# A change to a kernel

A Trainium2 kernel in raw Bass. Each change is traced through the code before it is run; then its result is given, and at the end why.

## The inputs

From the reference program:

~~~python
D_MODEL = 1024
BATCH = 1
SEQ = 256
DEPTH = 2
HEAD_DIM = 64
MOBA_HEADS = 8
MOBA_BLOCK = 256
MOBA_TOPK = 3
SB_HEADS = 8
MLA_HEADS = 8
MLA_Q_LORA = 256
MLA_KV_LORA = 128
MLA_NOPE = 64
MLA_ROPE = 32
MLA_V = 64
MLA_QK = MLA_NOPE + MLA_ROPE
ROPE_THETA = 500000.0
PARTIAL_ROT = HEAD_DIM // 4
Q_BLOCK = 128
D_FF = 2816
N_BRANCH = 3
BRANCH_W = 512
N_SUB = 3
EPS = 1e-6
MOBA_W = MOBA_HEADS * HEAD_DIM
SB_W = SB_HEADS * HEAD_DIM
SPLIT_1 = 3 * MOBA_W
SPLIT_2 = SPLIT_1 + 3 * SB_W
SPLIT_3 = SPLIT_2 + MLA_Q_LORA
SPLIT_4 = SPLIT_3 + MLA_KV_LORA
SPLIT_5 = SPLIT_4 + MLA_ROPE
N_IN = SPLIT_5 + N_BRANCH * D_MODEL
ROPE_THETA_2 = 10000.0
NORM_EPS = 1e-6
BIG = 1e9
NSA_HEADS = 8
NSA_KV_GROUPS = 2
NSA_HEADS_PER_GROUP = NSA_HEADS // NSA_KV_GROUPS
CMP_BLOCK = 32
CMP_STRIDE = 16
CMP_HIDDEN = 256
SLC_BLOCK = 64
SLC_TOPK = 16
WINDOW = 512
NSA_WIDTH = NSA_HEADS * HEAD_DIM
NSA_KV_WIDTH = NSA_KV_GROUPS * HEAD_DIM
DIFF_HEADS = 4
DIFF_QK_WIDTH = DIFF_HEADS * 2 * HEAD_DIM
def setup_inputs(seed=0):
    out = dict(first_inputs(seed))
    for name, value in second_inputs(seed + 1).items():
        if name != "x":
            out[name + "_2"] = value
    return out
def setup_inputs(seed=0):
    import zlib
    import numpy as np
    out = dict(_drawn_inputs(seed))
    spreads = {}
    factors = {'mla_q_norm': 4.281,
     'cmp_pos_k_2': 25.289,
     'cmp_k_w2_2': 2.675,
     'cmp_pos_v_2': 5.178,
     'diff_lq1_2': 4.712,
     'diff_lk1_2': 8.0,
     'diff_lq2_2': 3.483,
     'diff_lk2_2': 8.0,
     'diff_subln_2': 4.208,
     'sgu_norm_2': 8.0,
     'b_merge_2': 8.0,
     'sgu_b_2': 3.443,
     'ffn_norm_2': 2.92}
    for name, (base, spread) in spreads.items():
        noise = np.random.default_rng([zlib.crc32(name.encode()), seed]).standard_normal(out[name].shape)
        drawn = base * np.exp(spread * noise) if base else spread * noise
        out[name] = __import__('jax').numpy.asarray(drawn.astype(out[name].dtype))
    for name, factor in factors.items():
        out[name] = (out[name] * factor).astype(out[name].dtype)
    return out
~~~

## The kernel

This version passes the check below. Parts that the changes do not touch are left out, as marked.

~~~python
import math
from collections import Counter
from contextlib import ExitStack, contextmanager
import numpy as np
import concourse.bass as bass
from concourse import mybir
F32 = mybir.dt.float32
F32R = mybir.dt.float32r
I32 = mybir.dt.int32
ALU = mybir.AluOpType
ACT = mybir.ActivationFunctionType
AX = mybir.AxisListType
P = 128
S = 256
D = 1024
KD = D // P
DEPTH = 2
FF = 2816
HD = 64
HEADS = 8
NJ = FF // 256
TW = 2048
RING = 3
# ... lines 24 to 26 left out
MLA_QK = MLA_NOPE + MLA_ROPE
# ... lines 28 to 96 left out
    "tile_used": 75, "ug_ready": 1, "vq_ready": 1, "vr_ready": 1, "vs_ready": 1, "vsum_ready": 1, "wt_ready":
# ... lines 98 to 113 left out
        for turn, per in self.loops:
# ... lines 115 to 117 left out
    def counts(self, name):
        self.n[name] += 1
        return self.sems[name], UNIT.get(name, 1)
    def next(self, name, k=1):
        self.n[name] += k
        return self.sems[name], self.value(name, self.n[name])
    def nth(self, name, n):
        assert n >= 1, (name, n)
        return self.sems[name], self.value(name, n)
    @contextmanager
    def loop(self, count, per):
        before = Counter(self.n)
# ... lines 130 to 138 left out
def build(nc, w, ada, xin, cin, posin, const_in, block1_in, par1_in, block2_in, norms2_in, final_in, out):
    ctx = ExitStack()
    with ctx:
# ... lines 142 to 144 left out
        whi = sb("whi", [RING, TW], F32R)
        wlo = sb("wlo", [RING, TW], F32R)
        x = sb("x", [2, D])
        hx = sb("hx", [2, KD, S], F32R)
        hhi, hlo = hx[:, 0, :, :], hx[:, 1, :, :]
        yhi = sb("yhi", [2, 4, S], F32R)
# ... lines 151 to 157 left out
        set_a = sb("set_a", [20, S])
        set_b = sb("set_b", [12, S])
        bufA = sb("bufA", [2, 384])
        bufB = sb("bufB", [2, 384])
# ... lines 162 to 181 left out
        rsum = sb("rsum", [2, 2])
# ... lines 183 to 190 left out
        ps = ctx.enter_context(nc.psum_tensor("ps", [P, 8, 512], F32))
# ... lines 192 to 194 left out
        def c1(name):
            a, b = BLOCK1[name]
            return blk[:, a:b]
# ... lines 198 to 203 left out
        sq = set_a[:, 0:8, :]
# ... lines 205 to 260 left out
        cq_raw = set_a[:, 12:15, :]
        kr = merged[64:96, 7, :]
        gs = ff[:, :, :]
# ... lines 264 to 281 left out
        od = set_a[:, 8:12, :]
# ... lines 283 to 285 left out
        vg = set_a[:, 4:8, :].rearrange("p (t c) s -> p t (c s)", t=2)
# ... lines 287 to 292 left out
        early = adat[:, :, :].rearrange("p a (c s) -> p (a c) s", s=S)
        late = cact[:, :].rearrange("p (c s) -> p c s", s=S)
        def gates_at(n, half):
            return early[:, 4 * half:4 * half + 4, :] if n == 1 else late if (n, half) == (2, 1) else gs
# ... lines 297 to 303 left out
        class Instance:
            def __init__(self, q, k, units, scale, turns, values, pair_units, rows, double_turn, fused=False,
                         halves=True):
# ... lines 307 to 312 left out
        moba = Instance(q_moba, k_moba, 8, HD ** -0.5, 8, lambda u, kb: head_values(va, u, kb), 2,
                        lambda u: (64 * (u % 2), 64 * (u % 2) + 64), True)
        mla = Instance(q_mla, k_mla, 8, MLA_QK ** -0.5, 8, lambda u, kb: head_values(vm, u, kb), 2,
# ... lines 316 to 318 left out
        nsa = Instance(q_nsa, k_nsa, 16, HD ** -0.5, 16,
                       lambda u, kb: (v_slc, v_win)[nsa_branch(u)][:, kb, 128 + HD * (u // 8):128 + HD * (u // 8) + HD], 4,
                       lambda u: (64 * (u % 2), 64 * (u % 2) + 64), True)
        diff = Instance(q_sb, k_sb, 8, HD ** -0.5, 4, lambda u, kb: vb[:, kb, 128 * u:128 * u + 128], 1,
                        lambda u: (0, 128), False, fused=True)
        @block.sync
        def _(sp):
# ... lines 326 to 348 left out
        def _(pe):
            T = Tally(pe, sems)
            mm = nc.tensor.matmul
            free6 = [None]
            fresh_h = [False]
            def blocks(out_ap, pairs, start=True, stop=True, skip=False):
                last = None
                for i, (sh, sl, mh, ml) in enumerate(pairs):
                    first, end = i == 0, i == len(pairs) - 1
                    mm(out_ap, sh, mh, start=start and first, stop=False, skip_group_check=skip)
                    mm(out_ap, sh, ml, start=False, stop=False, skip_group_check=skip)
                    last = mm(out_ap, sl, mh, start=False, stop=stop and end, skip_group_check=skip)
                return last
            def tile():
                slot = T.n["lo_ready"] % RING
                pe.wait_ge(*T.next("lo_ready"))
                return slot
            def wait_bank6():
                if free6[0]:
                    pe.wait_ge(*T.nth(*free6[0]))
            def open_fill():
                k = T.n["fills"]
                T.n["fills"] += 1
# ... lines 372 to 378 stand in the diff
                        for i in range(chunks):
                            col = k * width + i * P
                            last = blocks(ps[:, bank, i * S:(i + 1) * S],
                                          [(whi[:, slot, col:col + P], wlo[:, slot, col:col + P],
                                            hhi[:, k, :], hlo[:, k, :])],
                                          start=(k == 0 and i == 0), stop=(k == KD - 1), skip=True)
# ... lines 385 to 395 stand in the diff
                                  [(hhi[:, k, t * P:(t + 1) * P], hlo[:, k, t * P:(t + 1) * P],
                                    whi[:, slot, k * S:(k + 1) * S], wlo[:, slot, k * S:(k + 1) * S])
                                   for k in range(KD)])
                return last
            def project(kind):
                slot = tile()
                bank = open_fill()
                last = features(bank, slot) if kind == "features" else tokens(bank, slot)
                last.then_inc(*T.counts("tile_used"))
# ... lines 405 to 436 left out
            def scores(ins, units):
                k = T.n["s_ready"]
                n = len(units)
                if units[0] >= 2:
                    pe.wait_ge(*T.nth("sm_ready", k + n - 2))
                for lo, hi, at in ((0, 128, slice(0, 128)), (128, 256, slice(128, 384))):
                    for i, u in enumerate(units):
                        last = mm(ps[:, (k + i) % 2, at], ins.q(u, lo, hi), ins.k(u, 0, hi), start=True, stop=True)
                        if lo:
                            last.then_inc(*T.counts("s_ready"))
            def turn(ins, u):
                k = T.n["t_ready"]
                pe.wait_ge(*T.next("p_ready"))
                back = 1 if ins.double_turn else 0
                if u > back:
                    pe.wait_ge(*T.nth("pt_ready", k - back))
                bank = 7 if ins.double_turn and u % 2 else 2
                src = bufB[:, 0 if ins.fused else u % 2, :]
                for i in range(3):
                    last = nc.tensor.transpose(ps[:, bank, i * P:(i + 1) * P], src[:, i * P:(i + 1) * P], ident)
                last.then_inc(*T.counts("t_ready"))
# ... lines 458 to 462 left out
            def weigh_whole(ins, u):
                open_pair()
                pe.wait_ge(*T.next("pt_ready"))
                o = ps[:, 3, 0:S]
                pT = bufC[:, u % 2, :]
                mm(o, ins.values(u, 0), pT[:, 0:256], start=True, stop=False, skip_group_check=True)
                mm(o[:, 128:256], ins.values(u, 1), pT[:, 256:384], start=False, stop=True, skip_group_check=True)\
                    .then_inc(*T.counts("o_ready"))
            def weigh(ins, u, ready, before=lambda u: None):
# ... lines 472 to 474 left out
                units = (u, u + 1)
# ... lines 476 to 482 left out
                for i in range(2):
                    mm(o[i], ins.values(units[i], 0), bufC[:, i, 0:256], start=first, stop=False,
                       skip_group_check=True)
                for i in range(2):
# ... lines 487 to 493 stand in the diff
                        elif s % 2 == 0:
                            scores(ins, (s, s + 1))
# ... lines 496 to 508 stand in the diff
            def sticks(beside):
                for s in range(HEADS + 3):
                    if s < HEADS and s % 2 == 0:
# ... lines 512 to 517 left out
                        for i in range(2):
                            mm(ps[:, (k + i) % 2, 256:384], k_sb(s + i, 128, 256), q_sb(s + i, 128, 256),
                               start=True, stop=True).then_inc(*T.counts("z_ready"))
# ... lines 521 to 541 stand in the diff
                if bank == 4:
                    pe.wait_ge(*T.nth("pj_out", T.n["fills"]))
                elif k >= 1:
                    pe.wait_ge(*T.nth("m_free", k))
                for i in range(4):
                    last = blocks(ps[:, bank + i // 2, (i % 2) * S:(i % 2 + 1) * S],
# ... lines 548 to 553 stand in the diff
            def wait_pairs():
                pe.wait_ge(*T.nth("y_ready", T.n["pairs"]))
            def output_projection(gate=None):
# ... lines 557 to 562 left out
                for c_ in range(2):
                    slot = tile()
                    rows(slot, 0, c_, 0)
                    rows(slot, 0, c_, 1).then_inc(*T.counts("tile_used"))
                pe.wait_ge(*T.next("ml_ready"))
                pe.wait_ge(*T.nth("pj_out", T.n["fills"]))
# ... lines 569 to 574 left out
                    rows(slot, 1, c_, 1).then_inc(*T.counts("tile_used"))
# ... lines 576 to 598 left out
                    features_wide(bank, slot).then_inc(*T.counts("tile_used"))
# ... lines 600 to 612 left out
                last.then_inc(*T.counts("tile_used"))
# ... lines 614 to 630 left out
            with T.loop(DEPTH, LAYER1):
# ... lines 632 to 636 left out
                for i in range(4):
                    project("features")
                    if i:
                        pe.wait_ge(*T.nth("pj_out", T.n["fills"] - 1))
                        rotate(c1("perm_moba"), set_a[:, 2 * i - 2:2 * i, :], ps[:, 6, :])
                project("tokens")
                pe.wait_ge(*T.nth("pj_out", T.n["fills"] - 1))
                rotate(c1("perm_moba"), set_a[:, 6:8, :], ps[:, 6, :])
                project("tokens")
# ... lines 646 to 662 stand in the diff
                    if s == 0:
                        slot = tile()
                        bank = open_fill()
                        blocks(ps[0:96, bank, 0:S], [(whi[:, slot, k * 96:(k + 1) * 96],
# ... lines 667 to 672 stand in the diff
                        mm(stat[:, 0, :], c1("inv256"), sq[:, 1, :], start=False, stop=True)
                        mm(stat[:, 1, :], c1("inv128"), sq[:, 2, :], start=True, stop=True)\
# ... lines 675 to 680 left out
                    elif s == 2:
                        slot = tile()
                        wait_h(3)
                        for i in range(4):
# ... lines 685 to 692 left out
                            last.then_inc(*T.counts("tile_used" if i == 3 else "part_ready"))
                        pe.wait_ge(*T.nth("pj_out", T.n["fills"] - 4))
                        rotate(c1("perm_mla")[64:96, 64:128], kr, ps[64:128, 6, 0:S])
                    elif s == 4:
# ... lines 697 to 707 left out
                        for t in range(2):
# ... lines 709 to 711 left out
                            last = blocks(ps[:, bank, :],
                                          [(smallhi[:, 512 + t * P:512 + (t + 1) * P],
# ... lines 714 to 737 stand in the diff
                merge_gate()
# ... lines 739 to 742 left out
            with T.loop(DEPTH, LAYER2) as layer:
# ... lines 744 to 748 left out
                pe.wait_ge(*T.nth("pj_out", T.n["fills"] - 1))
                rotate(c2("perm_half"), set_a[:, 0:2, :], ps[:, 6, :])
                project("features")
                pe.wait_ge(*T.nth("pj_out", T.n["fills"] - 1))
                rotate(c2("perm_half"), set_a[:, 2:4, :], ps[:, 6, :])
                for i in range(2):
                    slot = tile()
                    features(open_fill(), slot, chunks=1).then_inc(*T.counts("part_ready"))
                    tokens(open_fill(), slot).then_inc(*T.counts("tile_used"))
                    pe.wait_ge(*T.nth("pj_out", T.n["fills"] - 1))
                    rotate(c2("perm_half"), set_a[:, 8 + 2 * i:10 + 2 * i, :], ps[:, 6, :])
                slot = tile()
                features(open_fill(), slot, width=128, chunks=1).then_inc(*T.counts("tile_used"))
# ... lines 762 to 779 left out
                        last.then_inc(*T.counts("tile_used"))
# ... lines 781 to 823 left out
                pe.wait_ge(*T.nth("pj_out", T.n["fills"]))
                pe.wait_ge(*T.nth("rope_done", T.n["rot_ready"]))
                def beside_nsa(s):
# ... lines 827 to 829 left out
                    if s in (1, 3):
# ... lines 831 to 837 stand in the diff
                        return None
                    h = nsa_head(u)
                    return lambda o: mm(o, vcm[0:N_CMP, h // 4, :], pcT[:, 2 * h:2 * h + 2, :]
# ... lines 841 to 859 stand in the diff
                    pe.wait_ge(*T.next("sq_ready"))
                    for j in range(2):
# ... lines 862 to 868 stand in the diff
                    for n in range(2):
                        last = mm(ps[:, g // 2, (g % 2) * S + n * P:(g % 2) * S + (n + 1) * P],
# ... lines 871 to 876 stand in the diff
                merge_gate()
# ... lines 878 to 886 left out
        def _(act):
            T = Tally(act, sems)
            A = nc.scalar.activation
            def split_high():
# ... lines 891 to 893 left out
                if k - (RING - 1) >= 1:
                    act.wait_ge(*T.nth("tile_used", k - (RING - 1)))
                A(whi[:, slot, :], raw[:, slot, :], ACT.Copy).then_inc(*T.counts("hi_ready"))
            def split_ahead():
                if T.n["hi_ready"] < T.n["tile_used"] + RING:
                    split_high()
            def tile_done(wait=True):
                split_ahead()
                if wait:
                    act.wait_ge(*T.next("tile_used"))
                else:
                    T.n["tile_used"] += 1
            def taken(rows=P):
                bank = 4 + T.n["pj_out"] % 2
                return ps[0:rows, bank, :]
            def take(dst, scale=1.0, rows=P):
                A(dst, taken(rows).rearrange("p (a s) -> p a s", a=2) if len(dst.shape) == 3 else taken(rows),
                  ACT.Copy, scale=scale).then_inc(*T.counts("pj_out"))
# ... lines 912 to 986 left out
            def pair_taken(dst, n_units):
                T.n["o_ready"] += n_units
                act.wait_ge(*T.nth("o_ready", T.n["o_ready"]))
                A(dst, ps[:, 3, 0:S], ACT.Copy).then_inc(*T.counts("yhi_ready"))
            def exps(ins, u, t0):
                act.wait_ge(*T.next("sm_ready"))
                if u >= 2:
                    act.wait_ge(*T.nth("t_ready", t0 + (u // 2 if ins.fused else u - 1)))
                for i, (a, b) in enumerate(((0, 128), (128, 384))):
                    last = A(bufB[:, u % 2, a:b], bufA[:, u % 2, a:b], ACT.Exp, bias=nmax[:, u % 2, i:i + 1],
                             scale=-1.0, accum_out=esum[:, u % 2, i:i + 1])
                last.then_inc(*T.counts("e_ready"))
            def turned(ins, u, o0):
                act.wait_ge(*T.next("t_ready"))
                if u >= 2:
                    act.wait_ge(*T.nth("o_ready", o0 + u - 1))
                bank = 7 if ins.double_turn and u % 2 else 2
# ... lines 1004 to 1035 stand in the diff
                    if s < HEADS:
                        act.wait_ge(*T.next("zm_ready"))
                        if s >= 2:
                            act.wait_ge(*T.nth("r_ready", r0 + s - 1))
# ... lines 1040 to 1060 left out
            def gate_into(dst, n, half, i, free):
                tile_done()
                act.wait_ge(*T.nth("m_free", T.n["gates"] // 2 + free))
                c0 = n * KD + 4 * half + 2 * i
                bank = taken()
                for j in range(2):
                    last = A(dst[:, 2 * i + j, :], bank[:, j * S:(j + 1) * S], ACT.Tanh, scale=0.5,
                             bias=gate_b[:, c0 + j:c0 + j + 1])
                last.then_inc(*T.counts("pj_out"))
            def merge_step(k, n, half, later=False):
# ... lines 1071 to 1115 left out
                    act.wait_ge(*T.next("tile_used"))
# ... lines 1117 to 1127 left out
                T.n["tile_used"] += 1
# ... lines 1129 to 1145 left out
            with T.loop(DEPTH, LAYER1) as layer:
                sublayer_begin(modf[:, 0, 8:16], modf[:, 0, 0:8])
                with act.If(layer < 1):
                    act.wait_ge(sems["raw_full1"], 16)
                    A(whi[:, 1, :], raw[:, 1, :], ACT.Copy).then_inc(sems["hi_ready"], 1)
# ... lines 1151 to 1154 left out
                    take(set_a[:, 2 * i:2 * i + 2, :])
                for i in range(2):
# ... lines 1157 to 1178 stand in the diff
                        for i in range(3):
                            act.wait_ge(*T.next("t2_ready"))
# ... lines 1181 to 1191 left out
                    elif s == 4:
# ... lines 1193 to 1195 left out
                        act.wait_ge(*T.next("part_ready"))
                        take(vm[:, 0, :])
# ... lines 1198 to 1211 stand in the diff
                sublayer_begin(modf[:, 2, 8:16], modf[:, 2, 0:8])
                ffn(False)
            with T.loop(DEPTH, LAYER2) as layer:
# ... lines 1215 to 1272 left out
                def beside_nsa(s):
                    if s in (1, 3):
                        tile_done()
                        take(vb[:, :, (s // 2) * S:(s // 2 + 1) * S])
# ... lines 1277 to 1295 stand in the diff
                squares(od, 4, None, sq_od)
                act.drain()
# ... lines 1298 to 1306 left out
                A(rsum[:, 0, :], rsum[:, 0, :], ACT.Exp, scale=-0.5).then_inc(*T.counts("vr_ready"))
# ... lines 1308 to 1333 left out
        def _(v):
            T = Tally(v, sems)
            tt, ts, stt = nc.vector.tensor_tensor, nc.vector.tensor_scalar, nc.vector.scalar_tensor_tensor
# ... lines 1337 to 1348 left out
            def tile_done(wait=True):
                if T.n["lo_ready"] < T.n["tile_used"] + RING:
                    split_low()
                if wait:
                    v.wait_ge(*T.next("tile_used"))
                else:
                    T.n["tile_used"] += 1
# ... lines 1356 to 1446 left out
            def masks(ins, u, e0):
                bank = T.n["s_ready"] % 2
                v.wait_ge(*T.next("s_ready"))
                if u >= 2:
                    v.wait_ge(*T.nth("e_ready", e0 + u - 1))
                apart()
                for i, (a, b, m) in enumerate(((0, 128, c("negmask")[:, 128:256]), (128, 384, c("negmask")))):
                    last = nc.vector.tensor_tensor_reduce(bufA[:, u % 2, a:b], ps[:, bank, a:b], m, -ins.scale, 3e38,
                                                          ALU.add, ALU.min, nmax[:, u % 2, i:i + 1])
                last.then_inc(*T.counts("sm_ready"))
            def norms(ins, u, factor):
# ... lines 1458 to 1475 left out
            def pair_low(n, pair):
                v.wait_ge(*T.next("yhi_ready"))
                tt(ylo[:, n % 2, pair, :], ps[:, 3, 0:S],
# ... lines 1479 to 1498 stand in the diff
                    if 2 <= s <= HEADS + 1:
                        u = s - 2
                        v.wait_ge(*T.next("r_ready"))
                        tt(bufA[:, u % 2, :], bufA[:, u % 2, :], ps[:, 2, 0:384], ALU.add)\
                            .then_inc(*T.counts("arg_ready"))
# ... lines 1504 to 1510 left out
                    if 1 <= s <= HEADS:
                        u = s - 1
                        v.wait_ge(*T.next("l_ready"))
                        stt(out=bufB[:, u % 2, :], in0=bufA[:, u % 2, :], scalar=0.0, in1=bufB[:, u % 2, :],
                            op0=ALU.max, op1=ALU.add).then_inc(*T.counts("sp_ready"))
# ... lines 1516 to 1520 left out
            def merge_step(k, n, half, later=False, at=gs, bank=6):
# ... lines 1522 to 1539 left out
            def last_modulation(i):
                ada_unit(modc[:, 2, i:i + 1])
# ... lines 1542 to 1629 left out
                T.n["tile_used"] += 1
# ... lines 1631 to 1676 left out
            with T.loop(DEPTH, LAYER1) as layer:
# ... lines 1678 to 1691 left out
                tile_done(False)
                rope(set_a[:, 6:8, :], set_a[:, 6:8, :], rot6, over(cos1, 2), over(sin1, 2), rstd[:, :, :])
# ... lines 1694 to 1704 stand in the diff
                def beside_sticks(s):
                    if s == 0:
# ... lines 1707 to 1712 stand in the diff
                            stt(out=set_a[:, 4 + i, :], in0=cq_raw[:, i, :], scalar=g, in1=rstd[:, i // 2, :],
# ... lines 1714 to 1739 left out
                    if s < 8:
# ... lines 1741 to 1752 stand in the diff
                ffn(ada_units=2, ada_if=layer < DEPTH - 1, after=lambda: (gate_of(2, 0.5), new_gate()))
# ... lines 1754 to 1756 left out
            with T.loop(DEPTH, LAYER2) as layer:
# ... lines 1758 to 1822 left out
                tt(l30, l30, over(c("cmask01"), HEADS), ALU.mult).then_inc(*T.counts("cp_ready"))
                tile_done(False)
                T.n["pj_out"] += 1
                def beside_nsa(s):
# ... lines 1827 to 1859 stand in the diff
                               in1=yhi[:, 1, i, :].bitcast(F32), op0=ALU.mult, op1=ALU.subtract)
                last.then_inc(*T.counts("ol_ready"))
# ... lines 1862 to 1895 left out
        def _(g):
# ... lines 1897 to 1941 left out
    half = HD // 2
# ... lines 1943 to 2006 left out
    def merge(gates, g0, branch, n_, halves=(0, 1)):
        for half in halves:
# ... lines 2009 to 2027 left out
        last = inp["mix_w_branch"][l, 2]
# ... lines 2029 to 2051 left out
        for half in range(2):
# ... lines 2053 to 2113 left out
~~~

## The check

Each version is built for the chip and then run in the instruction-level simulator with its race detector on. The run must end, and the outputs must be finite and agree with the reference within bounds. A version can fail by a data race, a semaphore race, a deadlock, NaN or inf, wrong values, a read of memory that it has not written, or a refusal by the build. The simulator fills memory that was never written with NaN and refuses most reads of bytes that still belong to an earlier tile.

## Change 1, to the kernel above

~~~diff
--- before.py
+++ after.py
@@ -372,7 +372,7 @@
                 if k >= 2:
                     pe.wait_ge(*T.nth("pj_out", k - 1))
                 return 4 + k % 2
-            def features(bank, slot, width=256, nk=KD, chunks=2):
+            def features(bank, slot, width=256, chunks=2):
                 if fresh_h[0]:
                     for k in range(KD):
                         pe.wait_ge(*T.next("h_ready"))
@@ -385,11 +385,19 @@
                     fresh_h[0] = False
                     return last
                 for i in range(chunks):
-                    last = blocks(ps[:, bank, i * S:(i + 1) * S],
-                                  [(whi[:, slot, k * width + i * P:k * width + (i + 1) * P],
-                                    wlo[:, slot, k * width + i * P:k * width + (i + 1) * P],
-                                    hhi[:, k, :], hlo[:, k, :]) for k in range(nk)])
+                    last = chunk(bank, slot, i, width)
                 return last
+            def chunk(bank, slot, i, width=256):
+                return blocks(ps[:, bank, i * S:(i + 1) * S],
+                              [(whi[:, slot, k * width + i * P:k * width + (i + 1) * P],
+                                wlo[:, slot, k * width + i * P:k * width + (i + 1) * P],
+                                hhi[:, k, :], hlo[:, k, :]) for k in range(KD)])
+            def features_around(between):
+                slot = tile()
+                bank = open_fill()
+                chunk(bank, slot, 0)
+                between()
+                chunk(bank, slot, 1).then_inc(*T.counts("tile_used"))
             def tokens(bank, slot):
                 for t in range(2):
                     last = blocks(ps[:, bank, t * S:(t + 1) * S],
@@ -487,7 +495,7 @@
                     mm(o[i][:, 128:256], ins.values(units[i], 1), bufC[:, i, 256:384], start=False, stop=True,
                        skip_group_check=True).then_inc(*T.counts("o_ready"))
             def attend(ins, beside, before=lambda u: None, first_turn=lambda: None):
-                for s in range(ins.units + (2 if ins.fused else 3)):
+                for s in range(ins.units - 2):
                     if s < ins.units:
                         if not ins.halves:
                             scores(ins, (s,))
@@ -496,13 +504,13 @@
                     if s == 2:
                         first_turn()
                     if not ins.fused:
-                        if 2 <= s <= ins.units + 1:
+                        if s >= 2:
                             turn(ins, s - 2)
                         if s >= 4 and s % 2 == 0:
                             weigh(ins, s - 4, "pt_ready", before)
                     beside(s)
                     if ins.fused:
-                        if 1 <= s <= ins.units and s % 2 == 0:
+                        if s >= 2 and s % 2 == 0:
                             turn(ins, s // 2 - 1)
                         if s >= 3 and s % 2:
                             weigh_whole(ins, s // 2 - 1)
@@ -521,21 +529,22 @@
                     if s >= 4 and s % 2 == 0:
                         weigh(stick, s - 4, "w_ready")
                     beside(s)
-                    if 1 <= s <= HEADS:
-                        u = s - 1
-                        pe.wait_ge(*T.next("sp_ready"))
-                        if u >= 1:
-                            pe.wait_ge(*T.nth("arg_ready", T.n["r_ready"]))
-                        sp_ = bufB[:, u % 2, :]
-                        mm(ps[:, 2, 0:256], c1("neg_lower"), sp_[:, 0:256], start=True, stop=False,
-                           skip_group_check=True)
-                        mm(ps[:, 2, 128:256], c1("neg_ones"), sp_[:, 256:384], start=False, stop=True,
-                           skip_group_check=True)
-                        mm(ps[:, 2, 256:384], c1("neg_lower"), sp_[:, 256:384], start=True, stop=True,
-                           skip_group_check=True).then_inc(*T.counts("r_ready"))
+                    if 1 <= s < HEADS:
+                        sums(s - 1)
+            def sums(u):
+                pe.wait_ge(*T.next("sp_ready"))
+                if u >= 1:
+                    pe.wait_ge(*T.nth("arg_ready", T.n["r_ready"]))
+                sp_ = bufB[:, u % 2, :]
+                mm(ps[:, 2, 0:256], c1("neg_lower"), sp_[:, 0:256], start=True, stop=False,
+                   skip_group_check=True)
+                mm(ps[:, 2, 128:256], c1("neg_ones"), sp_[:, 256:384], start=False, stop=True,
+                   skip_group_check=True)
+                mm(ps[:, 2, 256:384], c1("neg_lower"), sp_[:, 256:384], start=True, stop=True,
+                   skip_group_check=True).then_inc(*T.counts("r_ready"))
             def merge_gate():
                 project("features")
-            def merge_branch(n, bank=6):
+            def merge_branch(n, bank=6, between=lambda: None):
                 slot = tile()
                 k = T.n["merges"]
                 T.n["merges"] += 1
@@ -548,6 +557,8 @@
                                   [(whi[:, slot, kk * 512 + i * P:kk * 512 + (i + 1) * P],
                                     wlo[:, slot, kk * 512 + i * P:kk * 512 + (i + 1) * P],
                                     yhi[:, n % 2, kk, :], ylo[:, n % 2, kk, :]) for kk in range(4)])
+                    if i == 0:
+                        between()
                 last.then_inc(*T.counts("tile_used"))
                 if bank == 6:
                     free6[0] = ("m_free", T.n["merges"])
@@ -646,17 +657,18 @@
                 pe.wait_ge(*T.nth("pj_out", T.n["fills"]))
                 pe.wait_ge(*T.nth("rope_done", T.n["rot_ready"]))
                 def beside_moba(s):
-                    if s < 4:
-                        project("features")
-                    elif s < 6:
-                        project("tokens")
-                    elif s == 6:
-                        project("features")
-                    elif s == 7:
-                        slot = tile()
-                        features(open_fill(), slot, width=128, chunks=1).then_inc(*T.counts("tile_used"))
+                    project("features" if s < 4 else "tokens")
                 attend(moba, beside_moba)
-                pe.wait_ge(*T.nth("pj_out", T.n["fills"]))
+                scores(moba, (6, 7))
+                turn(moba, 4)
+                weigh(moba, 2, "pt_ready")
+                features_around(lambda: turn(moba, 5))
+                slot = tile()
+                features(open_fill(), slot, width=128, chunks=1).then_inc(*T.counts("tile_used"))
+                turn(moba, 6)
+                weigh(moba, 4, "pt_ready")
+                turn(moba, 7)
+                pe.wait_ge(*T.nth("pj_out", T.n["fills"] - 1))
                 def rotate_q(i):
                     rotate(c1("perm_mla")[64:96, 64:128], set_a[64:96, 2 * i:2 * i + 2, :], ps[64:128, 6, :])
                 def beside_sticks(s):
@@ -667,6 +679,7 @@
                                                       wlo[:, slot, k * 96:(k + 1) * 96],
                                                       hhi[:, k, :], hlo[:, k, :]) for k in range(KD)])\
                             .then_inc(*T.counts("tile_used"))
+                        weigh(moba, 6, "pt_ready")
                         wait_bank6()
                         pe.wait_ge(*T.next("sq_ready", 2))
                         mm(stat[:, 0, :], c1("inv256"), sq[:, 0, :], start=True, stop=False)
@@ -714,24 +727,31 @@
                                             smalllo[:, 512 + t * P:512 + (t + 1) * P], wv[0], wv[1])])
                             last.then_inc(*T.counts("tile_used" if t == 1 else "part_ready"))
                             rotate_q(2 + t)
-                    elif s in (5, 8):
-                        if s == 5:
-                            wait_bank6()
+                    elif s == 5:
+                        wait_bank6()
                         merge_branch(0)
+                    elif s == 8:
+                        merge_branch(0, between=lambda: sums(7))
                 sticks(beside_sticks)
-                wait_pairs()
                 pe.wait_ge(*T.nth("pj_out", T.n["fills"]))
                 pe.wait_ge(*T.nth("rope_done", T.n["rot_ready"]))
                 pe.wait_ge(*T.next("kr_ready"))
                 def beside_mla(s):
-                    if s < 6:
-                        if s % 3 == 2:
-                            merge_branch(1)
-                        else:
-                            merge_gate()
-                    elif s in (6, 8):
+                    if s == 2:
+                        wait_pairs()
+                    if s % 3 == 2:
+                        merge_branch(1)
+                    else:
                         merge_gate()
                 attend(mla, beside_mla)
+                scores(mla, (6, 7))
+                turn(mla, 4)
+                weigh(mla, 2, "pt_ready")
+                features_around(lambda: turn(mla, 5))
+                turn(mla, 6)
+                weigh(mla, 4, "pt_ready")
+                features_around(lambda: turn(mla, 7))
+                weigh(mla, 6, "pt_ready")
                 merge_gate()
                 wait_pairs()
                 merge_branch(2)
@@ -831,7 +851,7 @@
                         project("tokens")
                     elif s in (5, 7):
                         project("features")
-                    elif s in (9, 11, 13, 15):
+                    elif s in (9, 11, 13):
                         merge_gate()
                 def compressed(u):
                     if nsa_branch(u):
@@ -841,19 +861,34 @@
                                         .rearrange("p a t -> p (a t)"), start=True, stop=False,
                                         skip_group_check=True)
                 attend(nsa, beside_nsa, compressed, lambda: pe.wait_ge(*T.next("ct_out")))
-                pe.wait_ge(*T.nth("pj_out", T.n["fills"]))
-                wait_pairs()
+                scores(nsa, (14, 15))
+                turn(nsa, 12)
+                weigh(nsa, 10, "pt_ready", compressed)
+                turn(nsa, 13)
+                def behind_13():
+                    turn(nsa, 14)
+                    weigh(nsa, 12, "pt_ready", compressed)
+                features_around(behind_13)
+                turn(nsa, 15)
+                pe.wait_ge(*T.nth("pj_out", T.n["fills"] - 1))
                 pe.wait_ge(*T.nth("rope_done", T.n["rot_ready"]))
                 def beside_diff(s):
                     if s in (0, 2):
                         project("tokens")
-                    elif s in (3, 4, 6, 8):
+                        if s == 0:
+                            weigh(nsa, 14, "pt_ready", compressed)
+                    elif s in (3, 4):
                         merge_gate()
-                    elif s in (5, 9):
-                        if s == 5:
-                            wait_bank6()
+                    elif s == 5:
+                        wait_bank6()
                         merge_branch(0)
                 attend(diff, beside_diff)
+                scores(diff, (6, 7))
+                features_around(lambda: turn(diff, 2))
+                weigh_whole(diff, 2)
+                features_around(lambda: turn(diff, 3))
+                weigh_whole(diff, 3)
+                merge_branch(0)
                 merge_gate()
                 wait_bank6()
                 for i in range(2):
@@ -862,7 +897,6 @@
                         last = mm(ps[:, 6 + i, j * S:(j + 1) * S], c2("inv128"), sq_od[:, 2 * i + j, :],
                                   start=True, stop=True)
                     last.then_inc(*T.counts("stat_ready"))
-                merge_gate()
                 pe.wait_ge(*T.next("vs_ready"))
                 pe.wait_ge(*T.next("wt_ready"))
                 for g in range(4):
@@ -871,6 +905,7 @@
                                   vg[:, n, g * P:(g + 1) * P], c2("sgu_wT")[:, g * P:(g + 1) * P],
                                   start=True, stop=True)
                 last.then_inc(*T.counts("sg_ready"))
+                merge_gate()
                 pe.wait_ge(*T.next("ol_ready"))
                 free6[0] = None
                 merge_branch(1)
@@ -1004,32 +1039,32 @@
                 A(bufC[:, u % 2, :], ps[:, bank, 0:384], ACT.Copy).then_inc(*T.counts("pt_ready"))
             def attend(ins, n, beside):
                 t0, o0 = T.n["t_ready"], T.n["o_ready"]
-                for s in range(ins.units + (2 if ins.fused else 3)):
-                    last = not ins.fused and ins.units - 1 <= s <= ins.units + 1
-                    if last:
-                        turned(ins, s - 2, o0)
+                for s in range(ins.units - 2):
                     split_ahead()
-                    if s < ins.units:
-                        exps(ins, s, t0)
+                    exps(ins, s, t0)
                     if not ins.fused:
-                        if 2 <= s < ins.units - 1:
+                        if s >= 2:
                             turned(ins, s - 2, o0)
                         if s >= 3 and (s - 2) % ins.pair_units == 0:
                             pair_taken(yhi[:, n % 2, (s - 3) // ins.pair_units, :], ins.pair_units)
                     beside(s)
                     if ins.fused:
-                        if 1 <= s <= ins.units and s % 2 == 0:
+                        if s >= 2 and s % 2 == 0:
                             turned(ins, s // 2 - 1, o0)
+                return t0, o0
             def sticks(n, beside):
                 r0, o0 = T.n["r_ready"], T.n["o_ready"]
                 for s in range(HEADS + 3):
-                    split_ahead()
+                    if s < HEADS:
+                        split_ahead()
                     if 2 <= s <= HEADS + 1:
                         u = s - 2
                         act.wait_ge(*T.next("arg_ready"))
                         if u >= 2:
                             act.wait_ge(*T.nth("o_ready", o0 + u - 1))
                         A(bufC[:, u % 2, :], bufA[:, u % 2, :], ACT.Exp).then_inc(*T.counts("w_ready"))
+                    if s >= HEADS:
+                        split_ahead()
                     latent = s in (2, 4)
                     if latent:
                         beside(s)
@@ -1157,22 +1192,28 @@
                     tile_done()
                     take(va[:, :, i * S:(i + 1) * S])
                 def beside_moba(s):
-                    if s >= 8:
-                        return
                     tile_done()
                     if s < 4:
                         take(set_b[:, 2 * s:2 * s + 2, :], scale=HD ** -0.5 if s < 2 else 1.0)
-                    elif s < 6:
+                    else:
                         take(vb[:, :, (s - 4) * S:(s - 3) * S])
-                    elif s == 6:
-                        take(cq_raw[:, 0:2, :])
-                    else:
-                        A(cq_raw[:, 2, :], taken()[:, 0:S], ACT.Copy).then_inc(*T.counts("pj_out"))
-                attend(moba, 0, beside_moba)
+                t0, o0 = attend(moba, 0, beside_moba)
+                exps(moba, 6, t0)
+                turned(moba, 4, o0)
+                pair_taken(yhi[:, 0, 1, :], 2)
+                split_ahead()
+                turned(moba, 5, o0)
+                exps(moba, 7, t0)
+                tile_done()
+                take(cq_raw[:, 0:2, :])
+                tile_done()
+                A(cq_raw[:, 2, :], taken()[:, 0:S], ACT.Copy).then_inc(*T.counts("pj_out"))
+                turned(moba, 6, o0)
+                pair_taken(yhi[:, 0, 2, :], 2)
+                turned(moba, 7, o0)
                 def beside_sticks(s):
                     if s == 0:
-                        A(sq[:, 0:2, :], cq_raw[:, 0:2, :], ACT.Square).then_inc(*T.counts("sq_ready"))
-                        A(sq[:, 2, :], cq_raw[:, 2, :], ACT.Square).then_inc(*T.counts("sq_ready"))
+                        pair_taken(yhi[:, 0, 3, :], 2)
                         root(2)
                         tile_done()
                         A(kr, ps[64:96, 4 + T.n["pj_out"] % 2, 0:S], ACT.Copy).then_inc(*T.counts("pj_out"))
@@ -1198,14 +1239,24 @@
                         tile_done()
                         take(vm[:, 1, :])
                         act.wait_ge(*T.next("kr_ready"))
+                A(sq[:, 0:2, :], cq_raw[:, 0:2, :], ACT.Square).then_inc(*T.counts("sq_ready"))
+                A(sq[:, 2, :], cq_raw[:, 2, :], ACT.Square).then_inc(*T.counts("sq_ready"))
                 sticks(1, beside_sticks)
-                def beside_mla(s):
-                    if s < 6:
-                        merge_step(s % 3, 1, s // 3)
-                    elif s in (6, 8):
-                        merge_step(s // 8, 2, 0)
                 use_exp_tanh()
-                attend(mla, 2, beside_mla)
+                t0, o0 = attend(mla, 2, lambda s: merge_step(s % 3, 1, s // 3))
+                split_ahead()
+                turned(mla, 4, o0)
+                pair_taken(yhi[:, 0, 1, :], 2)
+                exps(mla, 6, t0)
+                turned(mla, 5, o0)
+                exps(mla, 7, t0)
+                merge_step(0, 2, 0)
+                split_ahead()
+                turned(mla, 6, o0)
+                pair_taken(yhi[:, 0, 2, :], 2)
+                turned(mla, 7, o0)
+                merge_step(1, 2, 0)
+                pair_taken(yhi[:, 0, 3, :], 2)
                 last_merge()
                 use_ln_exp()
                 output_projection(False)
@@ -1277,19 +1328,39 @@
                     elif s in (5, 7):
                         tile_done()
                         take(u_act[:, s - 5:s - 3, :])
-                    elif s in (9, 11, 13, 15):
+                    elif s in (9, 11, 13):
                         gate_into(gates_at(1, (s - 9) // 4), 1, (s - 9) // 4, (s - 9) // 2 % 2, 0)
-                attend(nsa, 0, beside_nsa)
+                t0, o0 = attend(nsa, 0, beside_nsa)
+                split_ahead()
+                exps(nsa, 14, t0)
+                turned(nsa, 12, o0)
+                pair_taken(yhi[:, 0, 2, :], 4)
+                turned(nsa, 13, o0)
+                exps(nsa, 15, t0)
+                turned(nsa, 14, o0)
+                gate_into(gates_at(1, 1), 1, 1, 1, 0)
+                turned(nsa, 15, o0)
                 def beside_diff(s):
                     if s in (0, 2):
                         tile_done()
                         take(vg[:, :, s // 2 * S:(s // 2 + 1) * S])
-                    elif s in (3, 4, 6, 8):
-                        half = s // 6
-                        gate_into(gs, 0, half, (3, 4, 6, 8).index(s) % 2, half)
-                    elif s in (5, 9):
+                        if s == 0:
+                            pair_taken(yhi[:, 0, 3, :], 4)
+                    elif s in (3, 4):
+                        gate_into(gs, 0, 0, s - 3, 0)
+                    elif s == 5:
                         tile_done(False)
-                attend(diff, 1, beside_diff)
+                t0, _ = attend(diff, 1, beside_diff)
+                o0 = T.n["o_ready"]
+                split_ahead()
+                turned(diff, 2, o0)
+                exps(diff, 6, t0)
+                exps(diff, 7, t0)
+                gate_into(gs, 0, 1, 0, 1)
+                split_ahead()
+                turned(diff, 3, o0)
+                gate_into(gs, 0, 1, 1, 1)
+                tile_done(False)
                 T.n["o_ready"] += 4
                 A(vg[:, :, :], vg[:, :, :], ACT.Gelu_apprx_tanh)
                 act.wait_ge(*T.next("y_ready", 8))
@@ -1479,20 +1550,24 @@
                    yhi[:, n % 2, pair, :].bitcast(F32), ALU.subtract).then_inc(*T.counts("y_ready"))
             def attend(ins, n, beside, factor=lambda u: None):
                 e0, o0 = T.n["e_ready"], T.n["o_ready"]
-                for s in range(ins.units + (2 if ins.fused else 3)):
-                    if s < ins.units:
-                        masks(ins, s, e0)
-                    if 1 <= s <= ins.units:
+                for s in range(ins.units - 2):
+                    early = ins.halves and s >= 2 and s % 2 == 0
+                    if early:
+                        norms(ins, s - 1, factor(s - 1))
+                    masks(ins, s, e0)
+                    if s >= 1 and not early:
                         norms(ins, s - 1, factor(s - 1))
                     if not ins.fused and s >= 3 and (s - 2) % ins.pair_units == 0:
                         pair_low(n, (s - 3) // ins.pair_units)
                     beside(s)
                     if ins.fused:
                         if s >= 3 and s % 2:
-                            v.wait_ge(*T.nth("o_ready", o0 + s // 2))
-                            nc.vector.tensor_copy(od[:, s // 2 - 1, :], ps[:, 3, 0:S])\
-                                .then_inc(*T.counts("y_ready"))
+                            whole_taken(s // 2 - 1, o0)
                 T.n["o_ready"] += ins.turns
+                return e0, o0
+            def whole_taken(u, o0):
+                v.wait_ge(*T.nth("o_ready", o0 + u + 1))
+                nc.vector.tensor_copy(od[:, u, :], ps[:, 3, 0:S]).then_inc(*T.counts("y_ready"))
             def sticks(n, beside):
                 w0 = T.n["w_ready"]
                 for s in range(HEADS + 3):
@@ -1694,11 +1769,22 @@
                 tile_done(False)
                 T.n["pj_out"] += 6
                 def beside_moba(s):
-                    if s < 8:
-                        tile_done(False)
-                        T.n["pj_out"] += 1
-                        last_modulation(s)
-                attend(moba, 0, beside_moba)
+                    tile_done(False)
+                    T.n["pj_out"] += 1
+                    last_modulation(s)
+                e0, _ = attend(moba, 0, beside_moba)
+                norms(moba, 5, None)
+                masks(moba, 6, e0)
+                masks(moba, 7, e0)
+                pair_low(0, 1)
+                norms(moba, 6, None)
+                tile_done(False)
+                norms(moba, 7, None)
+                last_modulation(6)
+                tile_done(False)
+                last_modulation(7)
+                T.n["pj_out"] += 2
+                pair_low(0, 2)
                 def rope_q(i):
                     q_ = set_a[64:96, 2 * i:2 * i + 2, :]
                     rope(q_, q_, rot6[64:96], over(cosm, 2), over(sinm, 2), rstd[64:96, :, :])
@@ -1707,6 +1793,7 @@
                         tile_done(False)
                         T.n["pj_out"] += 1
                         T.n["sq_ready"] += 2
+                        pair_low(0, 3)
                         root()
                         for i in range(3):
                             g = p1("q_norm", i, 1) if i < 2 else p1("kv_norm")
@@ -1741,12 +1828,21 @@
                         last_modulation(8 + s)
                 sticks(1, beside_sticks)
                 def beside_mla(s):
-                    if s < 6:
-                        merge_step(s % 3, 1, s // 3)
+                    merge_step(s % 3, 1, s // 3)
+                    if s < 5:
                         last_modulation(16 + s)
-                    elif s in (6, 8):
-                        merge_step(s // 8, 2, 0)
-                attend(mla, 2, beside_mla)
+                e0, _ = attend(mla, 2, beside_mla)
+                norms(mla, 5, None)
+                masks(mla, 6, e0)
+                masks(mla, 7, e0)
+                pair_low(2, 1)
+                norms(mla, 6, None)
+                last_modulation(21)
+                merge_step(0, 2, 0)
+                norms(mla, 7, None)
+                pair_low(2, 2)
+                merge_step(1, 2, 0)
+                pair_low(2, 3)
                 last_merge(lambda half: last_modulation(22 + half))
                 output_projection(False, lambda: (gate_of(1, 1.0), new_gate(), shift_scale(2), new_gain()))
                 sublayer_begin()
@@ -1827,33 +1923,52 @@
                     if s in (3, 5, 7, 9):
                         q_ = set_b[:, s - 3:s - 1, :]
                         rope(q_, q_, rot6, over(cos2, 2), over(sin2, 2), rstd[:, :, :])
-                    if s < 16 and s % 2:
+                    if s % 2:
                         tile_done(False)
                         T.n["pj_out"] += 1
                 def branch_gate(u):
                     return gts[:, :, 3 * nsa_head(u) + 1 + nsa_branch(u)]
-                attend(nsa, 0, beside_nsa, branch_gate)
+                e0, _ = attend(nsa, 0, beside_nsa, branch_gate)
+                norms(nsa, 13, branch_gate(13))
+                masks(nsa, 14, e0)
+                masks(nsa, 15, e0)
+                pair_low(0, 2)
+                norms(nsa, 14, branch_gate(14))
+                norms(nsa, 15, branch_gate(15))
+                tile_done(False)
+                T.n["pj_out"] += 1
                 def beside_diff(s):
                     if s in (0, 2):
                         tile_done(False)
                         T.n["pj_out"] += 1
-                    elif s in (3, 4, 5, 6, 8, 9):
-                        i = (3, 4, 5, 6, 8, 9).index(s)
-                        merge_step(i % 3, 0, i // 3)
-                attend(diff, 1, beside_diff)
+                    elif s == 1:
+                        pair_low(0, 3)
+                    else:
+                        merge_step(s - 3, 0, 0)
+                e0, o0 = attend(diff, 1, beside_diff)
+                norms(diff, 5, None)
+                masks(diff, 6, e0)
+                masks(diff, 7, e0)
+                norms(diff, 6, None)
+                norms(diff, 7, None)
+                whole_taken(2, o0)
+                merge_step(0, 0, 1)
+                merge_step(1, 0, 1)
+                whole_taken(3, o0)
+                merge_step(2, 0, 1)
                 v.wait_ge(*T.next("vq_ready"))
                 tt(rsum[:, 0, :], esum[:, :, 0], esum[:, :, 1], ALU.add).then_inc(*T.counts("vsum_ready"))
                 T.n["sq_ready"] += 2
+                v.wait_ge(*T.next("vr_ready"))
+                for t in range(2):
+                    last = ts(vg[:, t, :], vg[:, t, :], rsum[:, 0, t:t + 1], None, ALU.mult)
+                last.then_inc(*T.counts("vs_ready"))
                 split_low()
                 for i in range(2):
                     root()
                     for j in range(2):
                         tt(odt[:, 2 * i + j, :], od[:, 2 * i + j, :], rstd[:, j, :], ALU.mult)\
                             .then_inc(*T.counts("odt_ready"))
-                v.wait_ge(*T.next("vr_ready"))
-                for t in range(2):
-                    last = ts(vg[:, t, :], vg[:, t, :], rsum[:, 0, t:t + 1], None, ALU.mult)
-                last.then_inc(*T.counts("vs_ready"))
                 for i in range(4):
                     v.wait_ge(*T.next("oh_ready"))
                     last = stt(out=ylo[:, 1, i, :], in0=odt[:, i, :], scalar=lam[:, 5:6],
~~~

### Trace

1. Hunks in order.
   - PE `features`/`chunk`/`features_around`: whi/wlo slot, fill banks 4/5, `tile_used`.
   - PE `attend`: loop cut to `ins.units - 2` steps; the tail units go to the callers.
   - PE `sums`: same matmuls into bank 2 and `r_ready`; unit 7 moves inside `merge_branch`, through `between`.
   - PE moba tail: `weigh(moba, 6)` moves into stick step 0; the pj_out wait is loosened by one.
   - PE mla, nsa and diff tails: `weigh(nsa, 14)` moves into diff step 0; several `wait_pairs` move or go.
   - ACT `attend` returns `t0, o0`; in `sticks` `split_ahead` moves for late steps; the tails are unrolled; the last moba and nsa `pair_taken` move into the next phase; the sq squares go before `sticks`.
   - DVE `attend`: `norms` goes before `masks` on even steps where `halves`; `whole_taken` is new; tails unrolled; the vg scaling goes before `odt`.

2. Does `chunk` keep the columns? `k * width + i * P`, with `range(KD)` in place of the old default nk=KD. The indices are identical. `features_around` bypasses the `fresh_h` branch, but each call follows projections of the same sublayer. Closed.

3. Moba tail, deadlock question. PE: `scores(6,7)` waits sm_ready 6 (masks 5). `turn(4)` waits p_ready 5 (norms 4, DVE step 5) and pt_ready 3 (turned 2, ACT step 4). ACT `exps(6)` waits sm_ready 7 and t_ready t0+5, which is turn 4. DVE `norms(5)` needs exps 5, which needs turn 3 at PE step 5; `masks(6)` needs e_ready 5. No cycle appears. `turn(5)` sits between chunks and needs norms 5 and turned 3, both earlier. `turn(6)` needs norms 6 after exps 6; `weigh(4)` needs turned 5; `turn(7)` needs exps 7, which waits for turn 5 and masks 7. All advance.

4. Tiles there. With n tiles consumed after step 5, ACT has hi_ready n+2. Its `split_ahead` makes n+3 after waiting tile_used n; the second `tile_done` makes n+4 after tile_used n+1. DVE follows with two `tile_done(False)`. Slots n and n+3 coincide and the wait covers that reuse.

5. Squares: `sq = set_a[:, 0:8, :]`, while the rotations put moba's features in set_a 0 to 7. ACT waited in `turned(moba, 7)` for t_ready 8, and PE matmuls complete in program order, so `scores(6,7)` are over. cq_raw's copies precede by several ACT instructions. No conflict over the score reads.

6. Banks in stick step 0. `weigh(moba, 6)` uses bank 3. It presumably waits pt_ready 8 (the wait lines inside `weigh` are left out), after which banks 2 and 7 are read out. Its `open_pair` body is left out too.

7. bufC across the moved weigh. PE reads bufC[0], bufC[1] for moba units 6, 7 in stick step 0. ACT's first stick write is `A(bufC[:, u % 2, :], bufA[:, u % 2, :], ACT.Exp)` at s=2, u=0, with no o_ready wait for u<2. `pair_taken(yhi[:, 0, 3, :], 2)` in ACT's step 0 waits for all eight moba o_ready, so units 0 and 1 are covered.

8. Units 2 and on: is `o0` still right? ACT `sticks` starts with `r0, o0 = T.n["r_ready"], T.n["o_ready"]`. ACT's T.n["o_ready"] moves only in `pair_taken` here, by n_units. Take B as the count before moba. Formerly four pairs were taken in `attend`, so o0 = B+8. Now pair 0 falls in `attend` (s=4) and pairs 1 and 2 in the tail; pair 3 is in `beside_sticks(0)`, after o0 was captured. So o0 = B+6.

9. Effect: at s=4, u=2, the wait is `o0 + u - 1` = B+7, i.e. moba unit 6, already met in step 0. The needed value is B+9, stick unit 0. At u=3 the wait is B+8, moba unit 7, where B+10 is needed. At u=4 it is B+9 where B+11 is needed. ACT at u=2 overwrites bufC[:, 0, :], which `weigh(stick, 0, "w_ready")` reads at PE step 4.

10. Does another edge order it? The write also waits arg_ready 3: DVE's add after r_ready 3, which is PE `sums(2)` at the end of step 3, before `weigh(stick, 0)`. ACT's zm_ready and `r_ready` waits of step 3 also concern earlier PE work. `split_ahead`'s `tile_used` wait is only for tiles ACT has already consumed. The hidden part of ACT's loop comes after this write in step 4; its step 3 run likely holds no wait for stick unit 0's `o_ready`. Any z_ready wait on DVE would at most reach matmuls placed before `weigh` in PE step 4. PE's weigh waits for the stick's w_ready 1 and 2 (units 0 and 1), not for the later write. Nothing orders PE's read before ACT's write.

11. Same question in diff: `pair_taken(yhi[:, 0, 3, :], 4)` runs inside `beside_diff(0)`. There `t0, _ = attend(diff, 1, beside_diff)` drops the stale value and `o0 = T.n["o_ready"]` recaptures it; inside `attend` only turned 0 and 1 occur, which do not use o0. Fine there, which leaves sticks the only stale capture.

12. Diff tail: `exps(6)` waits t0+3 (turn 2), fed by norms 5; `whole_taken(2)` follows weigh_whole 2; turn 3 needs norms 7, after exps 7. No cycle. In mla, `wait_pairs` at s=2 precedes `merge_branch(1)`. The dropped `wait_pairs` before diff's `merge_branch(0)` depends on the hidden `open_pair` in `weigh_whole(0)`; not judged.

13. Forecast: the stick phase of the first layer lets ACT overwrite bufC[0] while PE may still read unit 0's weights. The missing order exists on every schedule, so the race detector should report it; wrong values would be a consequence. No earlier deadlock or refusal was found.

Verdict before the run: it fails with a data race (chance of passing: 10 in 100).

### Result

The version failed with a data race.

~~~text
RaceCondition: Single-core race (core 0)
READ(set_a) without proper synchronization with prior op WRITE(set_a) which is Activation instruction #183, but this READ is only synchronized with Activation instructions through #182.
Prior Instruction I-7646 : ACT Activation wait:S[tile_used]>=R[Activation_tmp_7643] out=[dt.float32@set_a_set+3072:[[5120, 128], [1, 512]]] in=[dt.float32@ps_set+2048:[[4096, 128], [1, 512]], 0, 1, 0] func=ActivationFunctionType.Copy  update:S[pj_out]++1
Current Instruction I-7668 : ACT Activation out=[dt.float32@set_a_set:[[5120, 128], [1, 512]]] in=[dt.float32@set_a_set+3072:[[5120, 128], [1, 512]], 0, 1, 0] func=ActivationFunctionType.Square  update:S[sq_ready]++1
~~~

## Trying a fix

The message names one engine twice. ACT #183, I-7646, is `take(cq_raw[:, 0:2, :])`: set_a+3072 is 12 * 256, and it adds to `pj_out`. I-7668 is the first Square, reading those 512 elements with ACT synchronized through #182 only. The last moba fill waits `pj_out` two fills back, so the later `t_ready` waits do not carry this copy. The change put both Squares before `sticks` and loosened PE's wait to `T.n["fills"] - 1`. ACT must wait for its own latest `pj_out`, which covers both cq_raw copies while PE's loosened wait stays. Steps 8 to 10 hold: ACT `sticks` captures `o0` as B+6, before `beside_sticks(0)` takes pair 3. Recapturing it at u=0 restores B+8, before any stick pair is counted.

~~~diff
--- before.py
+++ after.py
@@ -1061,4 +1061,6 @@
                         u = s - 2
                         act.wait_ge(*T.next("arg_ready"))
+                        if u == 0:
+                            o0 = T.n["o_ready"]
                         if u >= 2:
                             act.wait_ge(*T.nth("o_ready", o0 + u - 1))
@@ -1240,4 +1242,5 @@
                         take(vm[:, 1, :])
                         act.wait_ge(*T.next("kr_ready"))
+                act.wait_ge(*T.nth("pj_out", T.n["pj_out"]))
                 A(sq[:, 0:2, :], cq_raw[:, 0:2, :], ACT.Square).then_inc(*T.counts("sq_ready"))
                 A(sq[:, 2, :], cq_raw[:, 2, :], ACT.Square).then_inc(*T.counts("sq_ready"))
~~~

The wait counts only increments ACT has already issued, so it cannot deadlock, and it puts both cq_raw copies before the Squares. At u=2 the restored count is B+9, which PE supplies in step 4 without needing ACT's third stick weight. The recapture assumes that the left-out lines call `beside(0)` in step 0. The larger risk is another missing edge in the unrolled mla, nsa or diff tails, hidden behind the first message. Chance of passing: 64 in 100.

The patched version passed the check.

The pass confirms that both edits together satisfy the check; the patched version was not run on a chip. The `pj_out` wait cures the reported fault and keeps the move. "ACT must wait" is too strong: squares placed after the first sticks' `zm_ready` wait would likely do. The loosened PE wait set nothing off, as restoring it alone would return nothing to ACT before the squares. The `o0` hunk, not tested alone, guesses where `beside(0)` runs.

## Why change 1 failed

The checker's message gives the rule: a read must be synchronized with the earlier write, even on one engine. Before the change the squares stood in `beside_sticks(0)`, behind PE's full `pj_out` wait and, likely, ACT's `zm_ready` wait.

Harm on a chip is unclear: the Trainium skill's VectorE page measures stale same-engine reads between consecutive instructions, and there one intervening DVE instruction removes them. Here five ACT instructions intervene, so the added wait gives the order that the checker asks for, but no run shows that a chip would have read stale data without it.

The trace in hindsight. The forecast data race came true by another cause: steps 8 to 10 and 13 point to `bufC`, the message names `set_a`.

Step 5 dismissed the reported pair with "cq_raw's copies precede by several ACT instructions". Issue order is not completion, and no wait there covers the first copy. Step 13 is wrong about the first failure: the squares come before `sticks`.

Step 8's count holds: o0 = B+6, where B+8 is needed. The patched version restores it at u=0, but no run reported that fault. Step 10 rests partly on left-out stick lines, steps 6 and 12 on the unseen `open_pair`.

To carry over. When a read is moved ahead of the wait that used to order it after its producer, even on the same engine, trace the remaining waits back to that exact write; intervening instructions do not satisfy the checker. When a count is captured at a phase start, recount the increments that moved past the capture.
